# A change to a kernel

A Trainium2 kernel in raw Bass. Each change is traced through the code before it is run; then its result is given, and at the end why.

## The inputs

From the reference program:

~~~python
D_MODEL = 1024
BATCH = 1
SEQ = 256
DEPTH = 2
CTX_LEN = 256
GRID_W = 64
HEAD_DIM = 64
N_Q_HEADS = 4
N_KV_HEADS = 2
Q_PER_KV = N_Q_HEADS // N_KV_HEADS
Q_W = N_Q_HEADS * HEAD_DIM
KV_W = N_KV_HEADS * HEAD_DIM
FOURIER_GROUPS = 4
FOURIER_GROUP_W = 64
F_W = FOURIER_GROUPS * FOURIER_GROUP_W
N_BRANCH = 4
BRANCH_W = 256
IN_W = 3 * (Q_W + 2 * KV_W) + F_W + N_BRANCH * D_MODEL
Q_BLOCK = 128
WINDOW = 128
NA_KH_MAX = 8
NA_KW = 16
ROPE_THETA = 10000.0
N_EXPERTS = 16
EXPERT_FF = 1024
EC_CAPACITY = 2
N_MOD = 6
DN_ALPHA = (2 * DEPTH) ** 0.25
DN_BETA = (8 * DEPTH) ** -0.25
LN_EPS = 1e-6
RMS_EPS = 1e-6
NEG_INF = -1e30
DEEPNORM_ALPHA = (2 * DEPTH) ** 0.25
DEEPNORM_BETA = (8 * DEPTH) ** -0.25
LN_EPS_2 = 1e-5
CONV_CH = D_MODEL
CONV_WIDTH = 31
SSM_INNER = D_MODEL
SSM_HEAD_DIM = 64
SSM_HEADS = SSM_INNER // SSM_HEAD_DIM
SSM_GROUPS = 2
SSM_HPG = SSM_HEADS // SSM_GROUPS
SSM_STATE = 128
SSM_CONV = 4
SSM_CHUNK = 128
EVEN_MIX = CONV_CH + SSM_INNER
GLA_HEADS = 4
def setup_inputs(seed=0):
    out = dict(first_inputs(seed))
    for name, value in second_inputs(seed + 1).items():
        if name != "x":
            out[name + "_2"] = value
    return out
def setup_inputs(seed=0):
    import zlib
    import numpy as np
    out = dict(_drawn_inputs(seed))
    spreads = {}
    factors = {'ctx': 8.0,
     'c_ctx': 3.891,
     'b_mod': 8.0,
     'qk_gain': 8.0,
     'sink_logit': 64.0,
     'na_rpb': 8.0,
     'even_conv_b_2': 8.0,
     'even_conv_ln_g_2': 8.0,
     'even_conv_ln_b_2': 8.0,
     'even_ssm_conv_b_2': 8.0,
     'even_d_skip_2': 8.0,
     'even_ssm_norm_g_2': 8.0,
     'odd_b_gate_2': 5.736,
     'odd_head_norm_g_2': 25.251}
    for name, (base, spread) in spreads.items():
        noise = np.random.default_rng([zlib.crc32(name.encode()), seed]).standard_normal(out[name].shape)
        drawn = base * np.exp(spread * noise) if base else spread * noise
        out[name] = __import__('jax').numpy.asarray(drawn.astype(out[name].dtype))
    for name, factor in factors.items():
        out[name] = (out[name] * factor).astype(out[name].dtype)
    return out
~~~

## The kernel

This version passes the check below. Parts that the changes do not touch are left out, as marked.

~~~python
from contextlib import ExitStack
import numpy as np
import concourse.bass as bass
from concourse import mybir
F32 = mybir.dt.float32
U32 = mybir.dt.uint32
ALU = mybir.AluOpType
ACT = mybir.ActivationFunctionType
AX = mybir.AxisListType
P = 128
D = 1024
KT = D // P
S = 256
TB = S // P
UNIT = 2048
UC = UNIT // KT
RING = 8
DEPTH = 2
HD = 64
E = 16
CAP = 32
NEG = -1e30
ALPHA = float((2 * DEPTH) ** 0.25)
EPS1, EPS2 = 1e-6, 1e-5
CONV_W, SSM_W = 31, 4
NORM_ACT = 6
SSM_HEADS = 16
GLA_CHUNK, GLA_TAU = 64, 16.0
EXPERT_UNITS = 12
GROUP = 4
# ... lines 31 to 37 stand in the diff
    at, out = 0, {}
    for name, width in widths:
        out[name] = (at, width)
        at += width
    return out, at
VEC, NVEC = columns([
    ("c", 2 * KT), ("b_mod", DEPTH * 48), ("ln1_g", DEPTH * KT), ("ln1_b", DEPTH * KT),
    ("ln2_g", DEPTH * KT), ("ln2_b", DEPTH * KT), ("ln_g", DEPTH * 3 * KT), ("ln_b", DEPTH * 3 * KT),
    ("conv_b", KT), ("conv_ln_g", KT), ("conv_ln_b", KT), ("ssm_conv_b", 12), ("ssm_norm_g", KT),
    ("b_gate", 4), ("head_norm_g", 2), ("conv_w", KT * CONV_W), ("ssm_conv_w", 12 * SSM_W),
    ("qk_gain", DEPTH * 2), ("sink", DEPTH * 4), ("d_skip", KT), ("dt_bias", 1), ("a_log", 1),
    ("w_router", DEPTH * KT * E), ("w_dt", KT * SSM_HEADS), ("w_low", KT * 16), ("w_gate2", 512)])
CON, NCON = columns([
    ("ident", P), ("eps", 2), ("mean", P), ("near", 64), ("iota", CAP), ("chunked", P), ("carry", S),
    ("causal", P), ("headmean", P), ("cos", S), ("sin", S), ("dft", 2 * P), ("seqcos", 2 * S), ("seqsin", 2 * S),
    ("window", TB * S)])
FIRST = CON["causal"][0]
MOD_SLOTS = 3
# ... lines 56 to 58 left out
def tile_places(early, late):
    used, last, places = {}, {}, []
# ... lines 61 to 64 left out
        last[s] = j
# ... lines 66 to 69 left out
def constants():
# ... lines 71 to 79 left out
    half, quarter = HD // 2, HD // 4
# ... lines 81 to 94 left out
    first = np.clip(p % 64 - 8, 0, 48)[:, None]
# ... lines 96 to 102 left out
def apart(w):
    n = w.shape[-1] // HD
    return w.reshape(w.shape[:-1] + (n, 2, 2, HD // 4)).swapaxes(-3, -2).reshape(w.shape)
def units_of(w):
    k, n = w.shape
    return w.reshape(k // D, KT, P, n // UC, UC).transpose(3, 0, 2, 1, 4).reshape(-1, P, UNIT)
def weight_stream(i):
    parts, parked = [units_of(i["w_mod"][0][:, :2 * D])], []
    for l in range(DEPTH):
        w = i["w_in"][l]
        w_in = units_of(np.concatenate([apart(w[:, :384]), w[:, 384:768], apart(w[:, 768:1152]), w[:, 1152:]], 1))
        parts.append(w_in[:7])
        for b in range(4):
            parts.append(w_in[7 + 4 * ORDER[b]:11 + 4 * ORDER[b]])
        parts += [units_of(i["w_out"][l]), units_of(i["xa_w_v_2"][l])[1:]]
# ... lines 118 to 126 stand in the diff
    even = units_of(i["even_w_in_2"][0][:, :4608])
    for c in range(4):
        parts += [even[c:c + 1], even[4 + c:5 + c]]
    even_out = units_of(i["even_w_out_2"][0])
    xa = [{n: units_of(i[f"xa_w_{n}_2"][l]) for n in "kvqo"} for l in range(DEPTH)]
    parts += [even[12:], even[8:12], xa[0]["k"], even_out[1::2], even_out[0::2]]
    for l in range(DEPTH):
        if l == 1:
            odd = units_of(i["odd_w_in_2"][0][:, :3072])
            parts += [odd, xa[1]["k"][:1], units_of(i["odd_w_out_2"][0])]
        early = [xa[l]["k"][1:2]] if l else [xa[l]["v"][:1]]
        parts += early + [xa[l]["q"], xa[l]["o"]]
        parts += [units_of(i["mlp_w1_2"][l]), units_of(i["mlp_w2_2"][l])]
    return np.concatenate(parts + parked, 0)
# ... lines 141 to 147 left out
def vectors(i):
# ... lines 149 to 164 left out
    put("sink", np.broadcast_to(i["sink_logit"].reshape(1, -1), (P, DEPTH * 4)))
# ... lines 166 to 168 left out
    put("w_router", i["w_router"].reshape(DEPTH, KT, P, E).transpose(2, 0, 1, 3))
# ... lines 170 to 173 left out
def neighbour_rows(rpb):
    rows = np.zeros(rpb.shape[:2] + (7, P), np.float32)
    rows[..., 48:79] = rpb[:, :, 4:11]
    col = np.arange(64)
# ... lines 178 to 184 stand in the diff
    def at(self, sem, more=1, less=0):
        self.skip(sem, more)
        value = self.n[sem.name] - less
        assert value > 0, sem.name
        per = self.per.get(sem.name, 0)
        return value if self.turn is None or not per else self.turn * per + value
    def skip(self, sem, more):
        self.n[sem.name] = self.n.get(sem.name, 0) + more
    def loop(self, times, per):
        return _Loop(self, times, per)
class _Loop:
    def __init__(self, count, times, per):
        self.count, self.times, self.per = count, times, {s.name: k for s, k in per}
    def __enter__(self):
        c = self.count
        self.fori = c.engine.Fori(0, self.times)
        self.start = dict(c.n)
        c.turn, c.per = self.fori.__enter__(), self.per
        return c.turn
    def __exit__(self, *what):
        done = self.fori.__exit__(*what)
        c = self.count
        for name, value in c.n.items():
            rise = value - self.start.get(name, 0)
            assert rise == self.per.get(name, 0), (name, rise)
            c.n[name] = self.start.get(name, 0) + rise * self.times
        c.turn, c.per = None, {}
# ... lines 212 to 218 stand in the diff
        def sem(name):
            return ctx.enter_context(nc.semaphore(name))
        ring = sb("ring", RING, UNIT)
        vec = sb("vec", NVEC)
        con = sb("con", NCON)
        h = sb("h", KT, 2 * S)
        u = sb("u", KT, 2 * S)
        mod = sb("mod", DEPTH * 48, 2)
# ... lines 227 to 229 left out
        slots = sb("slots", MOD_SLOTS, D)
        ps = ctx.enter_context(nc.psum_tensor("ps", [P, 8, 512], F32))
        def uflat(x):
            return x[:, :, :].rearrange("p k n -> p (k n)")
# ... lines 234 to 239 left out
        def part(at, *shape, of=arena, rows=P):
            n = int(np.prod(shape))
            v = of[0:rows, at:at + n]
            if len(shape) == 2:
                v = v.rearrange("p (a b) -> p a b", b=shape[1])
            if len(shape) == 3:
                v = v.rearrange("p (a b c) -> p a b c", b=shape[1], c=shape[2])
            if len(shape) == 4:
                v = v.rearrange("p (a b c d) -> p a b c d", b=shape[1], c=shape[2], d=shape[3])
            return v
# ... lines 250 to 262 left out
        quarter = [part(11776, 2, UC), part(12288, 2, UC)]
# ... lines 264 to 266 left out
        fmid = [part(12800, 2, 2 * S), part(13824, 2, 2 * S)]
        nsq = part(8704, 4, 512)
        rtmp = part(10752, 4, S)
        merged = [h, h[:, :, S:]]
# ... lines 271 to 280 stand in the diff
        hid = part(18432, KT, 64)
        xcur = part(18944, KT, 64)
# ... lines 283 to 291 stand in the diff
        rank = part(20608, TB, 2, E)
        top8 = part(20672, 4, 8)
        onesrow = part(20704, S)
        sq2 = part(0, KT, 512)
        last_banks = ((0, 1, 2, 3), (0, 1, 3, 6))
        hosted, late_banks = (2, 1), ((4, 5), (2,))
        late = [[part(19456, 2, UC), part(19968, 2, UC)], [part(13312, 2, UC)]]
# ... lines 299 to 346 left out
        constants_again = sem("constants_loaded_again")
# ... lines 348 to 356 left out
        loaded = [sem(f"unit_loaded_{s}") for s in range(RING)]
# ... lines 358 to 368 left out
        merged_step = sem("merged_step")
# ... lines 370 to 379 left out
        act_to_pe = sem("act_operands_ready")
# ... lines 381 to 393 left out
        normed = sem("normed_by_scalar")
        tail_normed = sem("normed_by_vector")
# ... lines 396 to 416 left out
        hidden_ready = sem("hidden_ready")
        y_kept = sem("outputs_kept")
        scattered = sem("scattered")
        gathered = sem("gathered")
        xs_kept = sem("gathered_kept")
        added = sem("scattered_added")
        xcur_ready = sem("expert_input_ready")
        parked_loaded = sem("parked_units_loaded")
# ... lines 425 to 427 left out
        def _(sp):
            early = VEC["ln1_g"][0]
            sp.dma_start(vec[:, 0:early], ap["vectors"][:, 0:early]).then_inc(vectors_loaded, 16)
            sp.dma_start(con[:, 0:P + 2], ap["constants"][:, 0:P + 2]).then_inc(vectors_loaded, 16)
            for s in range(RING):
                sp.dma_start(ring[:, s, :], units[s]).then_inc(loaded[s], 16)
            sp.dma_start(h[:, :, :], ap["tokens"]).then_inc(inputs_loaded, 16)
            sp.dma_start(vec[:, early:], ap["vectors"][:, early:]).then_inc(inputs_loaded, 16)
            for s in range(3):
                sp.wait_ge(units_used, s + 1)
                sp.dma_start(ring[:, s, :], units[RING + s]).then_inc(loaded[s], 16)
            sp.dma_start(con[:, P + 2:], ap["constants"][:, P + 2:]).then_inc(constants_loaded, 16)
# ... lines 440 to 446 stand in the diff
            def rounds(lo, hi, more):
                with sp.Fori(0, (hi - lo) // RING) as i:
# ... lines 449 to 462 stand in the diff
                if hi > NORM_ACT:
                    sp.wait_ge(tail_normed, (KT - NORM_ACT) * norms)
                sp.dma_start(out[:, lo:hi, :], h[:, lo:hi, 0:S]).then_inc(stored, 16)
            sp.wait_ge(stored, 32)
        @block.gpsimd
        def _(pool):
            def modulation_tiles(lo, hi):
                for j in range(lo, hi):
# ... lines 471 to 477 left out
            pool.wait_ge(conditions_ready, 1)
            modulation_tiles(0, MOD_LATE + MOD_SLOTS)
            pool.wait_ge(mixed, 24)
            modulation_tiles(MOD_LATE + MOD_SLOTS, MOD_TILES)
# ... lines 482 to 497 stand in the diff
                if l == 0:
                    for c in range(3):
                        pool.wait_ge(values_stored[c], 16)
# ... lines 501 to 506 stand in the diff
            pool.wait_ge(keys_stored, 16 * sum(hosted))
            for c in range(3):
                pool.wait_ge(values_stored[c], 16 * DEPTH)
            for l in range(DEPTH):
                pool.wait_ge(go_ready if l else ssm_normed, KT)
                for c in range(3):
                    pool.dma_start(xv[:, :, (c + 1) * UC:(c + 2) * UC], ap["early_values"][l, c]).then_inc(values_back, 16)
            for c in range(2):
                pool.dma_start(xk[:, 4 + 2 * c:6 + 2 * c, :], ap["late_units"][c]).then_inc(keys_back, 16)
            pool.dma_start(xv[:, :, 0:UC], ap["late_units"][2]).then_inc(keys_back, 16)
        @block.tensor
        def _(pe):
# ... lines 519 to 521 left out
            def unit():
                state["unit"] += 1
                return unit_at(state["unit"] - 1)
# ... lines 525 to 527 left out
            def pe_wait_unit(n):
                value = 16 * (n // RING + 1)
                if count.turn is None:
                    pe.wait_ge(loaded[n % RING], value)
                else:
                    pe.wait_ge(loaded[n % RING], count.turn * (16 * state["body"] // RING) + value)
            def loop(times, body, per):
                assert body % RING == 0
                state["body"] = body
                return count.loop(times, per)
            def after_loop(times, body, products=0):
                state["unit"] += (times - 1) * body
                state["product"] += (times - 1) * products
# ... lines 541 to 593 left out
            def normed_tile(kt):
                if kt < NORM_ACT:
                    pe.wait_ge(normed, at(normed))
                else:
                    pe.wait_ge(tail_normed, at(tail_normed))
# ... lines 599 to 644 left out
            def prepare(l, T):
# ... lines 646 to 657 left out
                pe.wait_ge(constants_again if l else constants_loaded, 16)
                pe.wait_ge(act_to_pe, at(act_to_pe))
                for t in range(4):
                    n = T if t < 2 else 512
                    last = nc.tensor.matmul(ps[:, (g if t < 2 else g2) + t % 2, 0:n], C("headmean"), nsq[:, t, 0:n],
                                            start=True, stop=True)
# ... lines 664 to 689 left out
            def mix_branches(l, T):
# ... lines 691 to 697 left out
                def scores(i):
                    k, b, t = pairs[i]
                    lo = 0 if b < TB else S
# ... lines 701 to 711 left out
                def turn(i, j):
# ... lines 713 to 723 left out
                def mix(i):
                    k, b, t = pairs[i]
                    n = i // 2
                    first = 0 if b < TB else TB
# ... lines 728 to 747 left out
                for chunk in range(16):
# ... lines 749 to 774 left out
                    else:
                        pe.wait_ge(merged_step, done)
# ... lines 777 to 783 left out
            def layer(l):
                T = 512 if l == 0 else S
                nb = T // P
                wsel, acc, y4, wpick = wsel_of[l], acc_of[l], y4_of[l], wpick_of[l]
# ... lines 788 to 810 left out
                project_and_normalize(merged[l], u, sq1, T, gated, gated[:, 1, :], after=shift_and_values,
                                      between=lambda: pe.wait_ge(memory_loaded, 16 * (l + 1)),
                                      arrived=lambda kt: pe.wait_ge(merged_step, 16 * l + 13 + kt // 2))
# ... lines 814 to 839 left out
                for b in range(nb):
                    for half in range(2):
                        n = 2 * b + half
                        if n >= 4:
                            pe.wait_ge(act_to_pe, at(act_to_pe))
# ... lines 845 to 849 left out
                pe.wait_ge(act_to_pe, at(act_to_pe, 4))
# ... lines 851 to 877 left out
                slots = CAP * nb // TB
                if l == 0:
                    pe.wait_ge(y_kept, at(y_kept))
                count.skip(added, 1)
                count.skip(xs_kept, 4)
                beside = P // slots
                pairs = 4 // beside
                def scatter(kt, bank, of, row):
                    for st in range(ns):
                        last = nc.tensor.matmul(ps[:, bank, st * S:(st + 1) * S], y4[of][:, st, kt * P:(kt + 1) * P],
                                                wsel[:, row, st * S:(st + 1) * S].rearrange("p a n -> p (a n)"),
                                                start=True, stop=True)
# ... lines 890 to 911 stand in the diff
                                                            start=(kt == 0), stop=(kt == KT - 1))
                                if kt == KT - 1:
                                    last.then_inc(units_used, 1)
# ... lines 915 to 929 stand in the diff
                            for p in range(pairs):
                                pe.wait_ge(hidden_ready, at(hidden_ready))
                                for t in range(2):
                                    last = nc.tensor.transpose(ps[:, 0 if p else 4, t * P:(t + 1) * P],
                                                               hv[:, p, t * P:(t + 1) * P], ident)
                                last.then_inc(pe_to_act, 1)
                            pe.wait_ge(xs_kept, at(xs_kept, 0))
                            gather(6, e4, bass.ds(turn * (2 * P) + (half + 1) * P, P))
# ... lines 938 to 960 stand in the diff
                        c, j, kt = n // (TB * KT), n // KT % TB, n % KT
                        if j == kt == 0:
                            late_unit["w"] = unit()
                        w = late_unit["w"]
# ... lines 965 to 974 left out
                else:
                    pe.wait_ge(memory_loaded, 16 * (DEPTH + 1))
                late_units(0, 6 if l == 0 else 4)
                pe.wait_ge(y_kept, at(y_kept, 0))
                pe.wait_ge(xs_kept, at(xs_kept, 0))
                pe.wait_ge(added, at(added, 0))
                g = claim()
                def last_scatters(lo):
                    for kt in (lo, lo + 1):
                        if kt >= 4:
                            pe.wait_ge(added, at(added, 0, less=3))
# ... lines 986 to 1010 left out
            def memory_attention(l):
                first = state["product"]
# ... lines 1013 to 1029 left out
                def scores(c):
                    pe.wait_ge(products_taken, first + c + 1)
# ... lines 1032 to 1041 left out
                def turn(c):
# ... lines 1043 to 1049 left out
                def mix(c):
                    pe.wait_ge(act_to_pe, at(act_to_pe))
                    bank = mixes[c]
# ... lines 1053 to 1079 left out
            def mlp():
# ... lines 1081 to 1084 left out
                kept = at(squares_kept, 16) - 16
                project_and_normalize(relu2, t1, t2, S, fold, leftover, groups=4,
                                      arrived=lambda kt: pe.wait_ge(squares_kept, kept + kt // 2 + 1))
            def even_mixer():
# ... lines 1089 to 1094 left out
                for c in range(4):
                    project(h, S)
                    if c == 0:
                        pe.wait_ge(keys_staged, sum(hosted))
# ... lines 1099 to 1119 left out
                bank = claim()
# ... lines 1121 to 1144 left out
                pe.wait_ge(memory_loaded, 16 * (DEPTH + 1))
# ... lines 1146 to 1163 left out
                for g in range(2):
                    pe.wait_ge(act_to_pe, at(act_to_pe))
# ... lines 1166 to 1200 left out
            def odd_mixer():
# ... lines 1202 to 1242 left out
                for c in range(3):
                    g = claim()
                    lo = c % 2 * GLA_CHUNK
# ... lines 1246 to 1270 left out
                for hd in range(4):
                    if hd % 2 == 0:
                        pe.wait_ge(act_to_pe, at(act_to_pe))
# ... lines 1274 to 1287 left out
        def _(act):
# ... lines 1289 to 1304 left out
            def normalize(x, sq, n, tiles, gain, shift, eps, table=None):
# ... lines 1306 to 1315 left out
                for kt in range(NORM_ACT):
                    if kt % 2 == 0:
                        act.wait_ge(scaled, at(scaled))
                    A(tiles[:, kt, 0:n], x[:, kt, 0:n], ACT.Identity, bias=shift[:, kt:kt + 1],
                      scale=gain[:, kt:kt + 1]).then_inc(normed, 1)
                count.skip(scaled, (KT - NORM_ACT) // 2)
                state["product"] += 1
            def shifted_normalize(x, sq, n, tiles, gain, shift, eps):
# ... lines 1324 to 1333 left out
                for kt in range(NORM_ACT):
                    if kt % 2 == 0:
                        act.wait_ge(scaled, at(scaled))
                    A(tiles[:, kt, 0:n], x[:, kt, 0:n], ACT.Identity, bias=shift[:, kt:kt + 1],
                      scale=gain[:, kt:kt + 1]).then_inc(normed, 1)
# ... lines 1339 to 1346 left out
            def load_bias(l):
                for hd in range(4):
                    for b in range(TB):
                        for r in range(2):
                            first = 3 - 2 * b - r
# ... lines 1352 to 1357 left out
            A(slots[:, 0:2, :], conditions[0], ACT.Tanh, scale=0.5).then_inc(conditions_turned, 1)
# ... lines 1359 to 1363 left out
            def mix_branches(l, T):
# ... lines 1365 to 1368 left out
                def exps(i):
# ... lines 1370 to 1372 left out
                    lo = 0 if b < TB else S
# ... lines 1374 to 1381 left out
                def copies(i):
                    if i >= len(pairs):
                        return
                    lo = 0 if pairs[i][1] < TB else S
                    if i >= 2:
                        act.wait_ge(mixed, before + i - 1)
                    for j in range(2):
                        act.wait_ge(turned, 2 * (before + i) + j + 1)
                        A(probT[i % 2][:, j, lo:512], ps[:, tb, lo:512], ACT.Copy).then_inc(turned_kept, 1)
# ... lines 1391 to 1398 left out
                if l == 0:
                    act.wait_ge(rotated, 2)
                    A(conditions[1], conditions[0], ACT.Copy).then_inc(conditions_moved, 1)
                for chunk in range(16):
                    done = 16 * l + chunk
                    if l == 0:
                        for j in range(2):
                            i = 2 * chunk + j
                            exps(i)
                            if j == 0:
                                act.wait_ge(gates_summed, done + 1)
                                if done:
                                    act.wait_ge(merged_step, done)
# ... lines 1412 to 1416 left out
                    else:
                        exps(chunk)
                        act.wait_ge(units_used, at(units_used))
                        act.wait_ge(merged_step, done)
# ... lines 1421 to 1423 left out
            def layer(l):
                T = 512 if l == 0 else S
                nb = T // P
                xs, acc = xs_of[l], acc_of[l]
                if l:
                    act.wait_ge(normed, 2 * NORM_ACT)
                    act.wait_ge(tail_normed, 2 * (KT - NORM_ACT))
                else:
                    act.wait_ge(units_used, RING + 1)
# ... lines 1433 to 1439 left out
                A(nsq[:, 2:4, :], qk[:, 2:4, :], ACT.Square).then_inc(act_to_pe, 1)
# ... lines 1441 to 1465 left out
                for b in range(nb):
                    for half in range(2):
                        act.wait_ge(pe_to_act, at(pe_to_act))
                        A(htok[:, b, half * 512:(half + 1) * 512], ps[:, 4 + (2 * b + half) % 4, :], ACT.Copy)\
                            .then_inc(act_to_pe, 1)
                stage(1)
                ns = nb // TB
                outputs = [(kt, st) for kt in range(KT) for st in range(ns)]
                for q in range(4):
                    count.skip(gathered, 1)
# ... lines 1476 to 1482 stand in the diff
                stage(2)
                act.wait_ge(values_stored[0], 16 * (l + 1))
                slots = CAP * nb // TB
                beside = P // slots
                pairs = 4 // beside
                def two_groups():
                    for e8 in range(TWO_GROUPS * GROUP):
                        e4 = e8 % GROUP
# ... lines 1491 to 1497 stand in the diff
                                .then_inc(act_to_dve, 1)
                        count.skip(units_used, 4)
                        for p in range(pairs):
                            act.wait_ge(pe_to_act, at(pe_to_act))
                            A(hid[:, 2 * beside * p:2 * beside * (p + 1), 0:slots].rearrange("p (j t) s -> p t j s", t=2),
                              ps[:, 0 if p else 4, 0:UC].rearrange("p (t j s) -> p t j s", t=2, s=slots), ACT.Copy)\
                                .then_inc(act_to_pe, 1)
                        count.skip(units_used, 4)
                if l:
                    for _ in range(E // (TWO_GROUPS * GROUP)):
                        two_groups()
                else:
                    with count.loop(E // (TWO_GROUPS * GROUP), [(units_used, TWO_GROUPS * GROUP_UNITS),
# ... lines 1511 to 1525 left out
            def memory_attention(l):
# ... lines 1527 to 1535 left out
                def keep_turned(c):
                    act.wait_ge(pe_to_act, at(pe_to_act))
                    A(xpT[c], ps[:, turn_ + c % 2, :].rearrange("p (a n) -> p a n", n=S), ACT.Copy).then_inc(act_to_pe, 1)
# ... lines 1539 to 1546 left out
            def even_mixer():
# ... lines 1548 to 1566 left out
                for c in range(6):
# ... lines 1568 to 1571 left out
                    A(xpad[:, 2 * c:2 * c + 2, SSM_W - 1:], ps[:, g:g + 2, 0:S], ACT.Copy).then_inc(products_taken, 1)
# ... lines 1573 to 1582 left out
                def squares(q):
                    act.wait_ge(dve_to_act, at(dve_to_act))
                    A(t2[:, 4 * q:4 * q + 4, :], mixin[:, KT + 4 * q:KT + 4 * q + 4, :], ACT.Square).then_inc(act_to_pe, 1)
                for p in range(KT):
# ... lines 1587 to 1592 left out
                    A(xk[:, p, :], ps[:, (key_bank + p % 2) % 8, 0:S], ACT.Copy).then_inc(keys_kept, 1)
# ... lines 1594 to 1599 left out
                for c in range(KT // 2):
                    if 2 * c < NORM_ACT:
                        act.wait_ge(normed, NORM_ACT * 2 * DEPTH + 2 * c + 2)
                    else:
                        act.wait_ge(tail_normed, (KT - NORM_ACT) * (2 * DEPTH + 1))
                    A(conv[:, 2 * c:2 * c + 2, :], mixin[:, 2 * c:2 * c + 2, :], ACT.Tanh).then_inc(act_to_dve, 1)
                count.skip(units_used, 4)
            def odd_mixer():
# ... lines 1608 to 1630 left out
                for q in range(2):
                    act.wait_ge(dve_to_act, at(dve_to_act))
                    A(t2[:, 4 * q:4 * q + 4, :], go[:, 4 * q:4 * q + 4, :], ACT.Square).then_inc(act_to_pe, 1)
# ... lines 1634 to 1651 left out
        def _(dve):
# ... lines 1653 to 1659 left out
            def product(more=1):
                dve.wait_ge(units_used, at(units_used, more))
# ... lines 1662 to 1668 left out
            def normalize(x, n, tiles, gain, shift):
# ... lines 1670 to 1682 left out
                for kt in range(NORM_ACT, KT):
                    v.tensor_scalar(tiles[:, kt, 0:n], x[:, kt, 0:n], gain[:, kt:kt + 1], shift[:, kt:kt + 1],
                                    ALU.mult, ALU.add).then_inc(tail_normed, 1)
            def shifted_normalize(x, sq, n, folded, rest, residual, less_shift, tiles, gain, shift):
# ... lines 1687 to 1703 left out
                v.tensor_tensor(rest[:, 0:n], x[:, 4, 0:n], x[:, 5, 0:n], ALU.add).then_inc(rest_folded, 1)
# ... lines 1705 to 1732 left out
                for kt in range(NORM_ACT, KT):
                    v.tensor_scalar(tiles[:, kt, 0:n], x[:, kt, 0:n], gain[:, kt:kt + 1], shift[:, kt:kt + 1],
                                    ALU.mult, ALU.add).then_inc(tail_normed, 1)
            def norm_done():
                dve.wait_ge(normed, NORM_ACT * state["norm"])
                dve.wait_ge(tail_normed, (KT - NORM_ACT) * state["norm"])
            def norm_tile(kt):
                if kt < NORM_ACT:
                    dve.wait_ge(normed, NORM_ACT * (state["norm"] - 1) + kt + 1)
                else:
                    dve.wait_ge(tail_normed, (KT - NORM_ACT) * (state["norm"] - 1) + kt + 1 - NORM_ACT)
# ... lines 1744 to 1802 left out
            def modulation_tiles(n, merges=0):
                for j in range(modulated_tiles["n"], min(modulated_tiles["n"] + n, MOD_TILES)):
# ... lines 1805 to 1809 left out
                    if j < MOD_BOTH:
                        if j:
                            dve.wait_ge(unread_written, j)
                        if merges > 4:
                            dve.wait_ge(merged_step, merges)
# ... lines 1815 to 1825 left out
            v.memset(mx[:, 1:2], 0.0).then_inc(y_kept, 1)
# ... lines 1827 to 1840 left out
            def prepare(l, T):
                ns = T // S
                def beside(place):
# ... lines 1844 to 1861 left out
                dve.wait_ge(constants_again if l else constants_loaded, 16)
# ... lines 1863 to 1899 left out
            def mix_branches(l, T):
# ... lines 1901 to 1907 left out
                def softmax(i):
# ... lines 1909 to 1911 left out
                    lo = 0 if b < TB else S
# ... lines 1913 to 1932 left out
                    v.tensor_tensor(pr, pr, wide(rec[:, q:q + 2], [P, 2, 512 - lo], 2), ALU.mult).then_inc(probs_ready, 1)
# ... lines 1934 to 1943 left out
                def merge(chunk):
# ... lines 1945 to 1949 left out
                    if slot == 0:
                        v.scalar_tensor_tensor(m, e, 1.0, y, ALU.add, ALU.mult).then_inc(merged_step, 1)
                    else:
                        dve.wait_ge(merged_step, 16 * l + chunk)
# ... lines 1954 to 1956 left out
                        v.tensor_tensor(m, m, t, ALU.add).then_inc(merged_step, 1)
# ... lines 1958 to 1978 left out
            def layer(l):
                T = 512 if l == 0 else S
                nb, ns = T // P, T // S
                xs, wsel, acc, y4, wpick = xs_of[l], wsel_of[l], acc_of[l], y4_of[l], wpick_of[l]
# ... lines 1983 to 2030 left out
                v.tensor_tensor(lg, lp, wide(peak, [P, TB, ns, E], 3), ALU.subtract).then_inc(dve_to_act, 1)
# ... lines 2032 to 2034 left out
                v.tensor_tensor(aff[:, :, 0:ns, :], lg, wide(rec[:, 0:nb].rearrange("p (b s) -> p b s", s=ns),
                                                             [P, TB, ns, E], 3), ALU.mult).then_inc(dve_to_pe, 1)
# ... lines 2037 to 2051 left out
                link(v.tensor_copy(rank[:, :, 0:ns, :], ps[:, 2, 0:TB * 2 * E]
                                        .rearrange("p (b s e) -> p b s e", b=TB, s=2)[:, :, 0:ns, :]))
                def pick_experts(lo, hi):
                    for st in range(ns):
                        for b in range(TB):
                            sel4 = pick[:, st * TB + b, lo * CAP:hi * CAP].rearrange("p (e n) -> p e n", n=CAP)
                            last = v.tensor_tensor(sel4, wide(rank[:, b, st, lo:hi], [P, hi - lo, CAP], 2),
                                                   wide(C("iota"), [P, hi - lo, CAP]), ALU.is_equal)
                    return last
                pick_experts(0, GROUP).then_inc(dve_to_pe, 1)
                pick_experts(GROUP, E)
# ... lines 2063 to 2072 stand in the diff
                    last.then_inc(xs_kept, 1)
                keep_gathered(0, 0, 0)
                settle()
                for st in range(ns):
                    for b in range(TB):
                        sel4 = pick[:, st * TB + b, 0:512].rearrange("p (e n) -> p e n", n=CAP)
                        last = v.tensor_tensor(wpick[:, st * TB + b, :].rearrange("p (e n) -> p e n", n=CAP), sel4,
                                               wide(aff[:, b, st, :], [P, E, CAP], 2), ALU.mult)
                last.then_inc(dve_to_pe, 1)
                count.skip(gathered, 1)
                keep_gathered(2, 2, 0)
                count.skip(gathered, 1)
                count.skip(units_used, 3)
                v.memset(wsel[:, 0, 0:T], 0.0)
                v.memset(y4[1], 0.0)
                for q in range(4):
                    dve.wait_ge(pe_to_dve, at(pe_to_dve))
                    v.tensor_copy(wsel[:, q + 1, 0:T], ps[:, 4 + q, 0:T])
                dve.wait_ge(units_used, at(units_used, 0, less=-1))
                v.tensor_scalar(acc[:, :, 0:T], h[:, :, 0:T], ALPHA, None, ALU.mult).then_inc(added, 1)
                dve.wait_ge(added, l * (1 + KT * (E // GROUP + 1)) + 1)
                beside = P // slots
                pairs = 4 // beside
                def add(kt, bank):
                    dve.wait_ge(scattered, at(scattered))
                    for st in range(ns):
                        cols = slice(st * S, (st + 1) * S)
                        last = v.scalar_tensor_tensor(acc[:, kt, cols], ps[:, bank, cols],
                                                      mod[:, l * 48 + 40 + kt, st:st + 1], acc[:, kt, cols],
                                                      ALU.mult, ALU.add)
                    last.then_inc(added, 1)
                def two_groups():
                    for e8 in range(TWO_GROUPS * GROUP):
                        e4, half = e8 % GROUP, e8 // GROUP
                        for p in range(pairs):
                            dve.wait_ge(act_to_dve, at(act_to_dve))
                            link(v.scalar_tensor_tensor(sg[:, p, :], sg[:, p, :], 1.0,
                                                        ps[:, p if pairs > 1 else e4 % 2, 0:UC], ALU.add, ALU.mult))
                        for p in range(pairs):
                            dve.wait_ge(units_used, at(units_used, beside + (4 if p == 0 else 0)))
# ... lines 2113 to 2119 stand in the diff
                                src = ps[j * slots + CAP * st:j * slots + CAP * (st + 1), 5, 0:pairs * UC]
                                last = v.tensor_copy(y4[half][CAP * e4:CAP * (e4 + 1), st, :]
                                                     .rearrange("p (a j n) -> p a j n", j=beside, n=UC)[:, :, j, :],
                                                     src.rearrange("p (a n) -> p a n", n=UC))
                        last.then_inc(y_kept, 1)
                        add(2 * e4 + 1, 7)
                if l:
                    for _ in range(E // (TWO_GROUPS * GROUP)):
                        two_groups()
                else:
                    with count.loop(E // (TWO_GROUPS * GROUP), [(units_used, TWO_GROUPS * GROUP_UNITS),
                                                                (act_to_dve, TWO_GROUPS * pairs * GROUP),
                                                                (scattered, TWO_GROUPS * KT), (gathered, TWO_GROUPS * GROUP),
                                                                (dve_step, TWO_GROUPS * pairs * GROUP)]):
                        two_groups()
                dve.wait_ge(added, (l + 1) * (1 + KT * (E // GROUP + 1)) - KT)
# ... lines 2136 to 2161 left out
            def memory_attention(l):
# ... lines 2163 to 2172 left out
                first = state["product"]
# ... lines 2174 to 2198 left out
                for c in range(4):
                    dve.wait_ge(pe_to_dve, at(pe_to_dve))
                    bank = mixes[c]
# ... lines 2202 to 2215 left out
            def even_mixer():
# ... lines 2217 to 2332 left out
                for c in range(3):
                    dve.wait_ge(values_stored[c], 16 * DEPTH)
                dve.wait_ge(keys_stored, 16 * sum(hosted))
# ... lines 2336 to 2496 left out
~~~

## The check

Each version is built for the chip and then run in the instruction-level simulator with its race detector on. The run must end, and the outputs must be finite and agree with the reference within bounds. A version can fail by a data race, a semaphore race, a deadlock, NaN or inf, wrong values, a read of memory that it has not written, or a refusal by the build. The simulator fills memory that was never written with NaN and refuses most reads of bytes that still belong to an earlier tile. The race detector takes semaphore waits and drains, with what follows from them, as order. Queue order serves between TensorE's matmuls and transposes, except in the row-tile case below; on another engine it does not order a compute instruction's write after an earlier compute instruction's read, whatever the distance. It also counts as data races, when nothing orders them, two engines on one PSUM bank and 32-partition quadrant, reads included; two matmuls from different row tiles of one tiling mode into one bank and quadrant; and two Pool instructions in which different Q7 cores both read or both write the same 16 partitions, the cores being counted from each operand's start partition. A wait on an engine's compute instruction covers its earlier compute instructions. Most reads of SBUF or PSUM bytes last written under another tensor's name are refused, padding included.

## Change 1, to the kernel above

~~~diff
--- before.py
+++ after.py
@@ -31,7 +31,7 @@
 LAG = 3
 GROUP_UNITS = GROUP * EXPERT_UNITS
 TWO_GROUPS = 2
-PARKED = 5
+PARKED = (5, 6)
 ORDER = (1, 0, 2, 3)
 KINDS = {0: 0, 2: 1, 3: 2}
 def columns(widths):
@@ -118,9 +118,12 @@
         for e in range(E):
             parts += [units_of(i["w_gate"][l, e]), units_of(i["w_up"][l, e])]
             down = units_of(i["w_down"][l, e])
-            if (l, e) == (1, E // 2):
-                parked = [down, parts[-1][3:]]
-                parts[-1] = parts[-1][:3]
+            if (l, e) == (0, 0):
+                parked += [parts[-2], parts[-1][:1]]
+                parts[-2:] = [parts[-1][1:], down]
+            elif (l, e) == (1, E // 2):
+                parked += [parts[-1][2:], down]
+                parts[-1] = parts[-1][:2]
             else:
                 parts.append(down)
         parts.append(units_of(i["xa_w_v_2"][1])[:1] if l else units_of(i["xa_w_k_2"][1])[2:])
@@ -178,7 +181,7 @@
     return rows[..., col[None] - col[:, None] + 63]
 def feature_major(x):
     return x.reshape(-1, KT, P).transpose(2, 1, 0)
-UNITS_TO_PARKED = DEPTH * (7 + 16 + 7 + E * EXPERT_UNITS) + 8 + 2 - E // 2 * EXPERT_UNITS + 7
+UNITS_TO_PARKED = (8 + 7 + 16 + 7, 8 + DEPTH * (7 + 16 + 7 + E * EXPERT_UNITS) + 2 - PARKED[0] - E // 2 * EXPERT_UNITS + 6)
 class Count:
     def __init__(self, engine):
         self.engine, self.n, self.turn, self.per = engine, {}, None, {}
@@ -212,7 +215,7 @@
         return done
 def build(nc, ap, out):
     units = ap["units"]
-    n_units = units.shape[0] - PARKED
+    n_units = units.shape[0] - sum(PARKED)
     with ExitStack() as ctx:
         def sb(name, *shape):
             return ctx.enter_context(nc.sbuf_tensor(name, [P, *shape], F32))
@@ -271,10 +274,10 @@
         again = part(0, KT, 512)
         gated = part(7680, 2, 512)
         sq1 = part(0, KT, 512)
-        xs_of = [part(0, KT, TWO_GROUPS * GROUP, 64), part(0, KT, TWO_GROUPS * GROUP, 32)]
+        xs_of = [[part(2048 * q, KT, GROUP, 64) for q in range(TWO_GROUPS)], [part(1024 * q, KT, GROUP, 32) for q in range(TWO_GROUPS)]]
         wsel_of = [part(6656, 5, 512), part(6656, 5, S)]
-        acc_of = [part(9216, KT, 512), part(9216, KT, S)]
-        early_mem = part(8704, KT, S)
+        acc_of = [h, h[:, :, 0:S]]
+        early_mem = slots[:, 0:2, :].rearrange("p a (k s) -> p (a k) s", s=S)
         staged = [part(at, TB, UC) for at in (18432, 13312, 13824)]
         y4_of = [[part(2 * D * q, 2, D, of=uflat(u)) for q in range(2)], [part(D * q, 1, D, of=uflat(u)) for q in range(2)]]
         htok = part(14336, 4, D)
@@ -283,9 +286,12 @@
         sg = part(19456, 2, UC)
         hv = part(19968, 2, UC)
         pick = part(4096, 4, 640)
-        wpick_of = [part(10752, 4, 512), part(5376, TB, 512)]
-        parked = [part(2048, KT, UC), part(11264, KT, UC), part(16384, KT, UC), part(2048, KT, UC, of=uflat(u)),
-                  part(CON["headmean"][0], KT, UC, of=con)]
+        wpick_of = [part(0, 4, 512, of=uflat(u)), part(5376, TB, 512)]
+        parked = [[part(2048, KT, UC), part(9216, KT, UC), part(11264, KT, UC), part(FIRST, KT, UC, of=con),
+                   part(2048, KT, UC, of=uflat(u))],
+                  [part(2048, KT, UC), part(11264, KT, UC), part(16384, KT, UC), part(2048, KT, UC, of=uflat(u)),
+                   part(CON["headmean"][0], KT, UC, of=con), part(9216, KT, UC)]]
+        parked_of = {(0, 0): dict(enumerate(parked[0])), (1, E // 2): dict(enumerate(parked[1], 6))}
         logit = part(19712, 4, E)
         aff = part(19776, TB, 2, E)
         rowa, rowb, rowc = part(19840, S), part(20096, S), part(20352, S)
@@ -440,7 +446,7 @@
             for s in range(3, RING):
                 sp.wait_ge(units_used, s + 1)
                 sp.dma_start(ring[:, s, :], units[RING + s]).then_inc(loaded[s], 16)
-            first, gap = 2 * RING, UNITS_TO_PARKED + RING
+            first, gaps = 2 * RING, [n + RING for n in UNITS_TO_PARKED]
             def fetch(s, released, unit):
                 sp.wait_ge(units_used, released)
                 sp.dma_start(ring[:, s, :], unit).then_inc(loaded[s], 16)
@@ -449,14 +455,11 @@
                     for s in range(RING):
                         fetch((lo + s) % RING, i * RING + lo + s - RING + 1 + more,
                               units[bass.ds(i * RING + lo + s, 1)].rearrange("a p n -> (a p) n"))
-            whole = first + (gap - first) // RING * RING
-            rounds(first, whole, 0)
-            for n in range(whole, gap):
-                fetch(n % RING, n - RING + 1, units[n])
-            rest = gap + (n_units - gap) // RING * RING
-            rounds(gap, rest, PARKED)
-            for n in range(rest, n_units):
-                fetch(n % RING, n - RING + 1 + PARKED, units[n])
+            for lo, hi, more in ((first, gaps[0], 0), (gaps[0], gaps[1], PARKED[0]), (gaps[1], n_units, sum(PARKED))):
+                rest = lo + (hi - lo) // RING * RING
+                rounds(lo, rest, more)
+                for n in range(rest, hi):
+                    fetch(n % RING, n - RING + 1 + more, units[n])
             norms = 5 * DEPTH + 1
             for lo, hi in ((0, 4), (4, KT)):
                 sp.wait_ge(normed, NORM_ACT * (norms - 1) + min(hi, NORM_ACT))
@@ -482,16 +485,25 @@
             for l in range(DEPTH):
                 if l == 0:
                     pool.wait_ge(mod_taken, MOD_TILES)
-                    pool.dma_start(con[:, FIRST:FIRST + UNIT], ap["constants"][:, FIRST:FIRST + UNIT]).then_inc(constants_again, 16)
                 pool.wait_ge(mixed, (24, 36)[l])
                 pool.dma_start(early_mem, ap["memory"]).then_inc(memory_loaded, 16)
-                if l:
+                def park(l, *places):
+                    for j in places:
+                        pool.dma_start(parked[l][j].rearrange("p k c -> p (k c)"), units[n_units + l * PARKED[0] + j])\
+                            .then_inc(parked_loaded, 16)
+                if l == 0:
+                    park(0, 3)
+                    pool.wait_ge(merged_step, 16)
+                    park(0, 1, 2)
+                    pool.wait_ge(normed, NORM_ACT)
+                    pool.wait_ge(tail_normed, KT - NORM_ACT)
+                    park(0, 0, 4)
+                else:
                     pool.wait_ge(normed, 2 * NORM_ACT + 1)
                     pool.dma_start(h[:, :, S:], ap["memory"]).then_inc(memory_loaded, 16)
                     pool.wait_ge(normed, 3 * NORM_ACT)
                     pool.wait_ge(tail_normed, 3 * (KT - NORM_ACT))
-                    for j in range(PARKED):
-                        pool.dma_start(parked[j].rearrange("p k c -> p (k c)"), units[n_units + j]).then_inc(parked_loaded, 16)
+                    park(1, *range(PARKED[1]))
                 for c in range(3):
                     pool.wait_ge(values_staged, 3 * l + c + 1)
                     pool.dma_start(ap["early_values"][l, c], staged[c]).then_inc(values_stored[c], 16)
@@ -501,6 +513,8 @@
                     pool.wait_ge(gathered, 4 + E - GROUP)
                     for q in range(2):
                         pool.dma_start(mem_parts[q], ap["memory"][:, 4 * q:4 * q + 4, :]).then_inc(memory_parts_loaded, 16)
+                    pool.wait_ge(normed, 2 * NORM_ACT)
+                    pool.dma_start(con[:, FIRST:FIRST + UNIT], ap["constants"][:, FIRST:FIRST + UNIT]).then_inc(constants_again, 16)
                 for c in range(hosted[l]):
                     pool.wait_ge(keys_staged, 2 * l + c + 1)
                     pool.dma_start(ap["late_units"][2 * l + c], late[l][c]).then_inc(keys_stored, 16)
@@ -890,22 +904,22 @@
                     last.then_inc(scattered, 1)
                     count.skip(added, 1)
                 def two_groups(turn):
-                    def chunks(bank, lo, lhsT):
-                        w = [unit() for _ in range(beside)]
+                    def chunks(bank, lo, lhsT, kept, first):
+                        w = [kept[first + j] if first + j in kept else unit() for j in range(beside)]
                         for kt in range(KT):
                             for j in range(beside):
                                 last = nc.tensor.matmul(ps[j * slots:(j + 1) * slots, bank, lo:lo + UC],
                                                         lhsT[:, kt, 0:slots], w[j][:, kt, :],
                                                         start=(kt == 0), stop=(kt == KT - 1))
                         last.then_inc(units_used, beside)
-                    def rolling(banks, lhsT, kept):
+                    def rolling(banks, lhsT, kept, first):
                         w = {}
                         n = 4 * len(banks)
                         for step in range(LAG * (n - 1) + KT):
                             for j in range(n):
                                 kt = step - LAG * j
                                 if kt == 0:
-                                    w[j] = kept[j] if j in kept else unit()
+                                    w[j] = kept[first + j] if first + j in kept else unit()
                                 if 0 <= kt < KT:
                                     last = nc.tensor.matmul(ps[j % 4 * slots:(j % 4 + 1) * slots, banks[j // 4], 0:UC],
                                                             lhsT[:, kt, 0:slots], w[j][:, kt, :],
@@ -915,15 +929,15 @@
                     for half in range(TWO_GROUPS):
                         for e4 in range(GROUP):
                             pe.wait_ge(xcur_ready, at(xcur_ready))
+                            kept = parked_of.get((l, (turn * TWO_GROUPS + half) * GROUP + e4), {})
+                            if kept:
+                                pe.wait_ge(parked_loaded, 16 * sum(PARKED[:l + 1]))
                             if pairs == 1:
-                                here = turn * TWO_GROUPS * GROUP + half * GROUP + e4 == E // 2
-                                if here:
-                                    pe.wait_ge(parked_loaded, 16 * PARKED)
-                                rolling((e4 % 2, 2 + e4 % 2), xcur, {7: parked[4]} if here else {})
+                                rolling((e4 % 2, 2 + e4 % 2), xcur, kept, 0)
                             else:
                                 for up in range(2):
                                     for p in range(pairs):
-                                        chunks(2 * up + p, 0, xcur)
+                                        chunks(2 * up + p, 0, xcur, kept, 4 * up + beside * p)
                             pe.wait_ge(y_kept, at(y_kept, 0))
                             pe.wait_ge(added, at(added, 0))
                             scatter(2 * e4, 7, 1 - half, bass.ds(turn * TWO_GROUPS + half, 1))
@@ -938,23 +952,15 @@
                             count.skip(xs_kept, 1)
                             pe.wait_ge(act_to_pe, at(act_to_pe, pairs))
                             if pairs == 1:
-                                rolling((5,), hid, dict(enumerate(parked[:4])) if here else {})
+                                rolling((5,), hid, kept, 8)
                             else:
                                 for p in range(pairs):
-                                    chunks(5, p * UC, hid)
+                                    chunks(5, p * UC, hid, kept, 8 + beside * p)
                             count.skip(y_kept, 1)
                             pe.wait_ge(added, at(added, 0))
                             scatter(2 * e4 + 1, 7, 1 - half, bass.ds(turn * TWO_GROUPS + half, 1))
-                if l:
-                    for turn in range(E // (TWO_GROUPS * GROUP)):
-                        two_groups(turn)
-                else:
-                    with loop(E // (TWO_GROUPS * GROUP), TWO_GROUPS * GROUP_UNITS,
-                              [(hidden_ready, TWO_GROUPS * pairs * GROUP), (y_kept, TWO_GROUPS * GROUP),
-                               (added, TWO_GROUPS * KT), (xcur_ready, TWO_GROUPS * GROUP), (xs_kept, TWO_GROUPS * GROUP),
-                               (act_to_pe, TWO_GROUPS * pairs * GROUP)]) as turn:
-                        two_groups(turn)
-                    after_loop(E // (TWO_GROUPS * GROUP), TWO_GROUPS * GROUP_UNITS)
+                for turn in range(E // (TWO_GROUPS * GROUP)):
+                    two_groups(turn)
                 late_unit = {}
                 def late_units(lo, hi):
                     for n in range(lo, hi):
@@ -1476,7 +1482,7 @@
                     if q % 2:
                         act.wait_ge(gathered, at(gathered, 0))
                         for j, (kt, st) in enumerate(outputs[2 * ns * q:2 * ns * (q + 1)]):
-                            last = A(xs[:, kt, 0:GROUP, st * CAP:(st + 1) * CAP],
+                            last = A(xs[0][:, kt, :, st * CAP:(st + 1) * CAP],
                                      ps[:, q, j * P:(j + 1) * P].rearrange("p (e n) -> p e n", n=CAP), ACT.Identity,
                                      scale=mod[:, l * 48 + 32 + kt, st:st + 1], bias=mod[:, l * 48 + 24 + kt, st:st + 1])
                         last.then_inc(xs_kept, 1)
@@ -1491,7 +1497,7 @@
                         if e4 == 0:
                             act.wait_ge(xs_kept, at(xs_kept, 4))
                         act.wait_ge(units_used, at(units_used, 0, less=4))
-                        A(xcur[:, :, 0:slots], xs[:, :, e8, 0:slots], ACT.Copy).then_inc(xcur_ready, 1)
+                        A(xcur[:, :, 0:slots], xs[e8 // GROUP][:, :, e4, 0:slots], ACT.Copy).then_inc(xcur_ready, 1)
                         for p in range(pairs):
                             act.wait_ge(units_used, at(units_used, beside))
                             A(sg[:, p, :], ps[:, p if pairs > 1 else e4 % 2, 0:UC], ACT.Tanh, scale=0.5)\
@@ -2063,10 +2069,10 @@
                 v.memset(pick[:, 0:nb, 512:640], 0.0)
                 slots = CAP * ns
                 outputs = [(kt, st) for kt in range(KT) for st in range(ns)]
-                def keep_gathered(bank, q, lo):
+                def keep_gathered(bank, q, half):
                     dve.wait_ge(gathered, at(gathered))
                     for j, (kt, st) in enumerate(outputs[2 * ns * q:2 * ns * (q + 1)]):
-                        last = v.tensor_scalar(xs[:, kt, lo:lo + GROUP, st * CAP:(st + 1) * CAP],
+                        last = v.tensor_scalar(xs[half][:, kt, :, st * CAP:(st + 1) * CAP],
                                                ps[:, bank, j * P:(j + 1) * P].rearrange("p (e n) -> p e n", n=CAP),
                                                mod[:, l * 48 + 32 + kt, st:st + 1], mod[:, l * 48 + 24 + kt, st:st + 1],
                                                ALU.mult, ALU.add)
@@ -2113,7 +2119,7 @@
                             v.tensor_tensor(hv[:, p, :], sg[:, p, :], ps[:, 2 + (p if pairs > 1 else e4 % 2), 0:UC],
                                             ALU.mult).then_inc(hidden_ready, 1)
                         add(2 * e4, 7)
-                        keep_gathered(6, e4, (1 - half) * GROUP)
+                        keep_gathered(6, e4, 1 - half)
                         dve.wait_ge(units_used, at(units_used, 4))
                         for st in range(ns):
                             for j in range(beside):
~~~

### Trace

1. Hunks in order.
 - `PARKED` becomes (5, 6).
 - `weight_stream` parks five units of expert (0,0), namely gate 0–3 and up 0, and six of expert (1,8), namely up 2–3 and down 0–3.
 - `UNITS_TO_PARKED` becomes a pair, and `n_units` subtracts the sum.
 - `xs_of` splits into two halves. `acc_of` moves to `h`. `early_mem` moves to `slots`. `wpick_of[0]` moves to `u`. `parked` gets two lists and `parked_of` is new.
 - SP fetches in three ranges.
 - Pool parks in both layers and reloads the constants later.
 - PE takes a `kept` dictionary in `chunks` and `rolling`, waits on `parked_loaded`, and unrolls layer 0.
 - ACT and DVE index `xs[half]`.

2. Stream counts. Before expert (0,0) come 8 units of `w_mod`, 7 + 16 of `w_in` and 7 of `w_out` plus values: 38, equal to `8 + 7 + 16 + 7`. For the second point, the two layers end at 8 + 444 + 2 - 5 = 449. Going back eight experts (96) gives 353, and the six kept in the stream (gate 0–3, up 0–1) give 359. The formula agrees.

3. SP fetch. `gaps` is [46, 367]. For 16 to 46, `rest` is 40 and units 40–45 go singly. Unit 46 uses slot 6 and waits for `46 - 8 + 1 + 5` = 44, which is the 38 earlier units, the five parked and stream unit 38. That is the occupant of slot 6, so the release is right. From 367 on, `more` is 11: unit 367 waits for 371, the 359 stream units, 11 parked and one more. No deadlock shows here.

4. Kept keys. In layer 0, `slots` is 64, `beside` 2 and `pairs` 2. `chunks` is called with `first` 0, 2, 4, 6, then 8 and 10. `parked_of[(0, 0)]` has keys 0–4, so gate 0–3 and up 0 come from the parked places and up 1 is the first `unit()`. The list concatenated is `[up[1:], down]`, in agreement. In layer 1 the keys are 6–11: up 2–3 from `rolling(..., 0)` and down from `rolling((5,), hid, kept, 8)`. The order `[up[2:], down]` matches.

5. Does unrolling layer 0 on PE lose counts? Removed are the `loop` and `after_loop`. The body now runs twice under Python with `turn` 0 and 1, so `at` counts directly and `unit()` advances by 91 for the real stream. ACT and DVE keep their own `count.loop`, which carries the same totals. `bass.ds(turn * TWO_GROUPS + half, 1)` with an integer was already the layer 1 form.

6. `xs` and parked place 0. `xs_of[0][1]` is arena 2048–4096, the same bytes as `parked[0][0]`. DVE writes that half only in `keep_gathered(6, e4, 1 - half)`, after `dve.wait_ge(gathered, ...)`. The PE `gather(6, ...)` follows the gate and up products of expert 0, which read the place. A TensorE completion covers earlier matmuls, so that reuse is ordered.

7. `acc_of[0] = h`. The scaling `v.tensor_scalar(acc[:, :, 0:T], h[:, :, 0:T], ALPHA, ...)` becomes an in-place operation with identical access patterns. The two ranges coincide element for element, so the partial-overlap hazard of the two-port mode does not arise. The wait `dve.wait_ge(units_used, at(units_used, 0, less=-1))` precedes it. Some earlier readers of `h` are in omitted lines, so this one stays open without deciding anything.

8. `early_mem` on `slots`: [2, 1024] regrouped as [8, 256] is one regular stride, and the Pool DMA follows `pool.wait_ge(mod_taken, MOD_TILES)`. The integer named `slots` inside `layer` is local and does not touch this buffer.

9. `parked[0][4] = part(2048, KT, UC, of=uflat(u))`. `UC` is 256, so this is columns 2048–4096 of `u`. Who else uses them in layer 0? `y4_of[0]` is `part(2*D*q, 2, D, of=uflat(u))` for q = 0, 1, so `y4[1]` is also columns 2048–4096: an exact overlap. In layer 1 `y4_of[1][1]` is only columns 1024–2048, which is why the same place was safe there.

10. When are those bytes written? Pool: `pool.wait_ge(normed, NORM_ACT)`, `pool.wait_ge(tail_normed, KT - NORM_ACT)`, `park(0, 0, 4)`. These are the values of the first normalization. DVE, later in layer 0 after the router and the selection: `v.memset(y4[1], 0.0)`. This line is outside every hunk and still runs. The DMA may start as soon as the first normalization ends and takes its own time to land; the memset is issued by another engine on its own path.

11. Does any wait place the memset against the DMA? The DMA's only completion signal is `parked_loaded`. Its printed waiter is PE, `pe.wait_ge(parked_loaded, 16 * sum(PARKED[:l + 1]))`, inside `two_groups` after `xcur_ready`. The DVE memset stands before `two_groups`, and the nearest waits on PE around it are `gathered` and `pe_to_dve`, which PE raises before reaching its parked wait. In the other direction the DMA waits only for normalization counts, which precede the memset on DVE. Later Pool work, such as the value stores that ACT waits for through `values_stored`, is only issued after the park. The Trainium skill's DMA page says that two DMAs on one queue are not ordered in completion and that only the full semaphore increment shows the data has landed. So two writes to columns 2048–4096 of `u` are unordered.

12. Can the zeros be harmless? Expert 0's up 0 is read from the same bytes by `chunks(2, 0, xcur, kept, 4)`. If the memset lands second, a quarter of the up weights becomes zero and the values are wrong. If the DMA lands second, the product is right, and the lagged `scatter(2 * e4, 7, 1 - half, ...)` multiplies finite weights by `wsel` row 0, which DVE zeroes, giving zero. Values therefore depend on the order, but the race exists on both.

13. `wpick_of[0]` at `u` columns 0–2048 shares `y4[0]`. `y4[0]` is first written in half 0 after `units_used` of the down product, well after the `wpick` products that fill banks 4–7 and are copied under `pe_to_dve`. That reuse is covered by those waits.

14. Parked place 3 lies on the constants from `FIRST`, and the reload now waits for `normed` at `2 * NORM_ACT`, after expert 0; `constants_again` is waited for in layer 1. Places 1 and 2 follow `merged_step` at 16; some users of arena 9216–13312 are in omitted lines.

15. Ranking. The stream counts, kept keys and unrolled loop close. The overlap of step 9 is met in layer 0, before the expert loop, and holds on every schedule: the Pool-queue DMA of the parked up unit and the DVE memset of `y4[1]` write the same bytes with no wait between. Wrong values would follow if the run continued past it. The forecast is a data race.

Verdict before the run: it fails with a data race (chance of passing: 4 in 100).

### Result

The version failed with a data race.

~~~text
RaceCondition: Single-core race (core 0)
WRITE(u) without proper synchronization with prior op WRITE(u) that updates parked_units_loaded to 80, but this WRITE only waited on parked_units_loaded >= 0. The prior op is SDMA packets on SWDGE queue 0 (qPoolDynamic) engines 0,1,2,3,4,5,6,7,8,9,10,11,12,13,14,15 (#86 on engine 0).
Prior Instruction I-525 :  PL DMACopy out=[dt.float32@u_set+2048:[[4096, 128], [1, 2048]]] in=[dt.float32@units_set+151257088:[[2048, 128], [1, 2048]]] queue=qPoolDynamic mode=Copy oob_is_err=True cce_op=AluOpType.bypass single_packet=False ant_dge_precooked=False  update:S[parked_units_loaded]+=16
Current Instruction I-12596 : DVE Memset out=[dt.float32@u_set+2048:[[4096, 128], [1, 2048]]] mode=Const constant=0 
~~~

## Trying a fix

Steps 9 to 11 found it: I-525 is `park(0, 0, 4)` filling `parked[0][4]`, I-12596 is `v.memset(y4[1], 0.0)`, both on `u_set+2048`; 80 is five loads times 16. A wait would let zeros destroy up 0, so layer 0 must drop the memset.

~~~diff
--- before.py
+++ after.py
@@ -2091,5 +2091,6 @@
                 count.skip(units_used, 3)
                 v.memset(wsel[:, 0, 0:T], 0.0)
-                v.memset(y4[1], 0.0)
+                if l:
+                    v.memset(y4[1], 0.0)
                 for q in range(4):
                     dve.wait_ge(pe_to_dve, at(pe_to_dve))
~~~

The parked unit fills all 2048 columns and 128 partitions of `y4[1]`. PE waits for 80 before its first scatter, and finite weights times the zeroed `wsel` row 0 give zero. DVE writes `y4[1]` in half 1 only after PE's `units_used`. Layer 1 keeps its memset, on other columns, and no count moves. The risk is a hidden second fault: `acc_of` on `h`, or parked places 1 and 2, against users in left-out lines. Chance of passing: 73 in 100.

The patched version passed the check.

The run confirms that dropping the layer 0 memset cures the race; the patched version was not run on a chip. It adds no order and keeps every parked place; it gives up only the layer 0 clearing, whose zeros are not needed. The cause's "must drop the memset" is too strong: "A wait would let zeros destroy up 0" holds for DVE waiting on the load, not for Pool waiting on the memset. No other printed place needs mending.

## Why change 1 failed

The deciding rule, from the check's description and the message, is that a DMA's write and an engine's write to the same bytes need an order that follows from semaphore waits and drains, in one direction or the other.

The kernel before the change parked only in layer 1, where `y4_of[1][1]` is columns 1024–2048.

A chip is exposed too. The Trainium skill's DMA page says that only the full semaphore increment shows that the data has landed. A memset landing after the load and before PE reads the place would zero a quarter of expert 0's up weights (not run).

The trace in hindsight. The trace's forecast was right, and steps 9 to 11 decided it.

One count is loose. Step 5 says "`unit()` advances by 91", which holds for the first trip only. The second trip takes 96, so layer 0's expert loop takes 187 stream units.

The counts 38, 359, 44 and 371 recount correctly. Step 12's argument about `wsel` row 0 is what the repair relies on. Its case of the memset landing second is too broad: no printed wait puts the memset before PE's read of up 0, and a memset after that read would do no harm. Step 15's "Wrong values would follow" is too strong for the same reason, since the values depend on the order.

Steps 7, 8, 13 and 14 lean on left-out readers of `h`, `slots`, `u` and the arena. The patched version keeps those placements and passed, which settles them for the check. No second fault showed.

To carry over. When a prefetch place that was safe in one layer is reused in another, recompute its column range against that layer's views of the same tensor, and look for initialising writes such as a memset in unchanged lines that no wait orders against the load in either direction.
